# A change to a kernel

A Trainium2 kernel in raw Bass. Each change is traced through the code before it is run; then its result is given, and at the end why.

## The inputs

From the reference program:

~~~python
D_MODEL = 1024
BATCH = 1
SEQ = 512
DEPTH = 1
DEC_BATCH = 8
DEC_SEQ = 4
PAST_LEN = 4096
PAGE_SIZE = 128
MLA_HEADS = 8
QK_NOPE = 64
QK_ROPE = 32
V_HEAD = 64
Q_LORA = 256
KV_LORA = 128
FOX_HEADS = 8
FOX_HEAD_DIM = 64
FOX_W = FOX_HEADS * FOX_HEAD_DIM
MIX_WIDTH = MLA_HEADS * V_HEAD + FOX_W
IN_SIZES = (Q_LORA, KV_LORA, QK_ROPE, FOX_W, FOX_W, FOX_W, FOX_HEADS)
N_IN = sum(IN_SIZES)
IN_SPLITS = tuple(int(v) for v in np.cumsum(IN_SIZES)[:-1])
N_GROUPS = 4
EXPERTS_PER_GROUP = 8
TOP_K = 2
D_EXPERT = 256
Q_BLOCK = 128
ROPE_THETA = 10000.0
EPS = 1e-6
NEG = -1e30
MLA_SCALE = (QK_NOPE + QK_ROPE) ** -0.5
FOX_SCALE = FOX_HEAD_DIM ** -0.5
kernel_name = "hymba_mla_fox_hier_moe_step"
~~~

The reference program's inputs, by name, type and shape:

~~~text
x_prompt: float32 [1, 512, 1024]
x_sample: float32 [8, 4, 1024]
cache_mla_latent: float32 [320, 1, 128, 128]
cache_mla_krope: float32 [320, 1, 128, 32]
cache_fox_k: float32 [320, 1, 128, 8, 64]
cache_fox_v: float32 [320, 1, 128, 8, 64]
cache_fox_logf: float32 [320, 1, 128, 8]
page_table: int32 [8, 32]
c_prompt: float32 [1, 1024]
c_sample: float32 [8, 1024]
w_ada: float32 [1, 1024, 6144]
b_ada: float32 [1, 6144]
g_pre_mix: float32 [1, 1024]
g_post_mix: float32 [1, 1024]
g_pre_ffn: float32 [1, 1024]
g_post_ffn: float32 [1, 1024]
w_in: float32 [1, 1024, 1960]
b_forget: float32 [1, 8]
g_q_lora: float32 [1, 256]
g_kv_lora: float32 [1, 128]
w_uq: float32 [1, 256, 8, 96]
w_uk: float32 [1, 8, 128, 64]
w_uv: float32 [1, 8, 128, 64]
w_o: float32 [1, 1024, 1024]
w_group_router: float32 [1, 1024, 4]
b_group_router: float32 [1, 4]
w_expert_router: float32 [1, 1024, 4, 8]
b_expert_router: float32 [1, 4, 8]
w_gate: float32 [1, 4, 8, 1024, 256]
w_up: float32 [1, 4, 8, 1024, 256]
w_down: float32 [1, 4, 8, 256, 1024]
~~~

## The kernel

This version passes the check below. Parts that the changes do not touch are left out, as marked.

~~~python
from contextlib import ExitStack
import numpy as np
import concourse.bass as bass
from concourse import mybir
F32 = mybir.dt.float32
I32 = mybir.dt.int32
U32 = mybir.dt.uint32
ALU = mybir.AluOpType
ACT = mybir.ActivationFunctionType
AX = mybir.AxisListType
P = 128
D = 1024
KD = D // P
SEQ, NB, NS = 512, 8, 4
RS = NB * NS
PT = SEQ // P
NT = PT + 1
TOK = SEQ + RS
H = 8
QL, KL, R, NOPE, VH, FD = 256, 128, 32, 64, 64, 64
# ... lines 21 to 23 left out
CJ = 4
NC = NJ // CJ
# ... lines 26 to 32 stand in the diff
YROWS = EXP * CAP + OVER * OB
EPS = 1e-6
NEG = -1e30
MLA_SCALE = (NOPE + R) ** -0.5
FOX_SCALE = FD ** -0.5
HQ = H * NS
CIN = QL + KL + R + H
def side_by_side(tab):
    at, where, parts = 0, {}, []
    for name, a in tab.items():
# ... lines 43 to 45 left out
    return np.concatenate(parts, axis=1), where
def constants():
    p = np.arange(P)
    tab = {}
# ... lines 50 to 60 left out
    half = R // 2
# ... lines 62 to 76 left out
    m[:HQ] = np.tile(np.where(np.arange(NS)[None, :] <= (np.arange(HQ) % NS)[:, None], 0.0, NEG), (1, 2))
# ... lines 78 to 80 left out
    tab["sel_prompt"] = m
    m = np.zeros((P, RS))
    m[1:1 + NB] = np.arange(NB)[:, None] == r[None, :] // NS
    tab["sel_sample"] = m
    tab["quarter"] = (p % QPP)[:, None]
    tab["first8"] = np.tile(8.0 - np.arange(8), (P, 1))
    return side_by_side(tab)
def moe_constants():
    p = np.arange(P)
    tab = {}
# ... lines 91 to 96 stand in the diff
        self.at = {n: i for i, n in enumerate(names)}
        self.per = [(len(names) + 1) // 2, len(names) // 2]
    def bank(self, name):
        return self.at[name] % 2
# ... lines 101 to 108 left out
def layer(nc, a, o, cst, where, hs_rows, y_rows, cst2, where2):
    U = Units(LOOP_UNITS)
    with ExitStack() as ctx:
        ps = ctx.enter_context(nc.psum_tensor("ps", [P, 4096], F32))
        used = [0]
        def region(n):
            used[0] += n
            return ctx.enter_context(nc.sbuf_tensor(f"region{used[0]}", [P, n], F32))
        def sb(n, at=None):
            r, off = at or (region(n), 0)
            return r[:, off:off + n]
        def plus(at, n):
            return at[0], at[1] + n
        def split(v, **k):
            (key, n), = k.items()
            return v.rearrange(f"p (a {key}) -> p a {key}", **k)
        s = {}
        def sem(name):
            if name not in s:
                s[name] = ctx.enter_context(nc.semaphore(name))
            return s[name]
        def bank(i, n=512):
            return ps[:, 512 * i:512 * i + n]
# ... lines 132 to 136 left out
        HT0 = (region(KD * TOK), 0)
# ... lines 138 to 153 left out
        fkTs = split(sb(4 * RS), b=RS)
# ... lines 155 to 162 stand in the diff
        st = sb(40)
        idx = sb(NB * (NC + 1) + 16)
        SCR = (region(52900 - used[0]), 0)
        ring = [split(sb(4096, plus(SCR, 4096 * i)), b=512) for i in range(3)]
        R2 = plus(SCR, 3 * 4096)
        mod = sb(6 * D, R2)
        xn = [sb(D, plus(R2, 6144)), sb(D, plus(R2, 7168))]
        zc = split(sb(NT * CIN, R2), b=CIN)
        cqT = split(sb(2 * TOK, plus(R2, 2120)), b=TOK)
        wuq = split(sb(2 * 768, plus(R2, 3208)), b=768)
# ... lines 173 to 187 left out
        slot = [split(sb(2048, plus(SCR, 2048 * i)), b=512) for i in range(4)]
# ... lines 189 to 223 left out
        wo = split(sb(KD * D, SCR), b=D)
        gb = sb(D, plus(SCR, 8192))
        gbs = sb(D, plus(SCR, 9216))
        yt = [sb(D, plus(SCR, 10240)), sb(D, plus(SCR, 11264))]
        xn2 = [sb(D, plus(SCR, 12288)), sb(D, plus(SCR, 13312))]
        wr = split(sb(KD * 36, plus(SCR, 14336)), b=36)
        rt0 = plus(SCR, 14336 + 288)
        lg = split(sb(NT * 36, rt0), b=36)
        rtmp = [sb(NT * 8, plus(rt0, 340 + 40 * i)) for i in range(8)]
        EW = plus(SCR, 15400)
# ... lines 234 to 250 stand in the diff
        placei = split(krT4[:, 20:20 + 2 * NT], b=NT).bitcast(U32)
# ... lines 252 to 254 left out
        ybase = [krT4[:, 432 + EXP * q:432 + EXP * (q + 1)] for q in range(2)]
# ... lines 256 to 263 stand in the diff
        def zdst(i, t):
# ... lines 265 to 267 left out
        def _(sp):
            sp.dma_start(ctab, cst).then_inc(sem("const_in"), 16)
            sp.dma_start(c9[0:1, :], a["c_prompt"]).then_inc(sem("c_in"), 16)
            sp.dma_start(c9[1:1 + NB, :], a["c_sample"]).then_inc(sem("c_in"), 16)
            w_ada = a["w_ada"][0].rearrange("(k p) n -> p k n", p=P)
            for n in range(12):
# ... lines 274 to 276 left out
                if n == 0:
                    sp.dma_start(b9[0:9, :], a["b_ada"].broadcast_to([9, 6 * D])).then_inc(sem("g_in"), 16)
                    for i, nme in enumerate(names):
                        sp.dma_start(g9[0:9, i, :], a[nme].broadcast_to([9, D])).then_inc(sem("g_in"), 16)
                    for ap, nme in ((gq, "g_q_lora"), (gkv, "g_kv_lora"), (bfg, "b_forget"), (brt[:, 0:NG], "b_group_router")):
                        sp.dma_start(ap, a[nme].broadcast_to([P, ap.shape[1]])).then_inc(sem("vec_in"), 16)
                    sp.dma_start(brt[:, NG:36], a["b_expert_router"].rearrange("l g e -> l (g e)").broadcast_to([P, 32])).then_inc(sem("vec_in"), 16)
# ... lines 284 to 288 left out
            for i in range(4):
# ... lines 290 to 293 left out
                    sp.dma_start(ring[0][:, :, head:CIN], w_in[:, :, head + 3 * FW:head + 3 * FW + H]).then_inc(sem("ring0"), 16)
# ... lines 295 to 308 stand in the diff
                sp.dma_start(o["p_" + nme][0, 0].rearrange("(t p) h d -> p t (h d)", p=P), zf[:, 0:PT, c0:c0 + FW]).then_inc(sem("rows_out"), 16)
                sp.dma_start(o["s_" + nme].rearrange("b l s h d -> (b l s) (h d)"), zf[0:RS, PT, c0:c0 + FW]).then_inc(sem("rows_out"), 16)
            sp.wait_ge(sem("rows_ready"), 3)
            for nme, v in (("ckv", ckvn), ("kr", krn), ("lf", lfn)):
                sp.dma_start(o["p_" + nme][0, 0].rearrange("(t p) n -> p t n", p=P), v[:, 0:PT, :]).then_inc(sem("rows_out"), 16)
# ... lines 314 to 320 stand in the diff
                sp.dma_start(cnew[0:NS, :], o["s_ckv"][bass.ds(b, 1), 0].rearrange("b s n -> (b s) n")).then_inc(sem("new_in"), 16)
# ... lines 322 to 334 left out
            def load_expert(e, q, done):
                for src, dst in ((wg, wgu[q][:, :, 0:F]), (wu, wgu[q][:, :, F:2 * F]), (wd, wdn[q][:, :, :])):
                    sp.dma_start(dst, src[bass.ds(e, 1)].rearrange("e p k f -> (e p) k f")).then_inc(done, 16)
# ... lines 338 to 342 left out
            with sp.Fori(1, EXP // 4) as i:
                for q in range(4):
                    sp.wait_ge(sem("down"), 4 * i + q - 3)
# ... lines 346 to 348 left out
            with sp.If(flag > 0):
                sp.wait_ge(sem("down"), EXP)
                for m in range(OVER):
                    if m:
                        sp.wait_ge(sem("down"), EXP + 2 * m)
                    e = sp.value_load(olisti[0:1, m:m + 1], min_val=0, max_val=EXP - 1)
                    load_expert(e, 0, sem("ew_in0"))
# ... lines 356 to 364 stand in the diff
            sp.dma_start(o["y_prompt"][0].rearrange("(t p) n -> p t n", p=P), x[:, 0:PT, :]).then_inc(sem("y_out"), 16)
            sp.dma_start(o["y_sample"].rearrange("b s n -> (b s) n"), x[0:RS, PT, :]).then_inc(sem("y_out"), 16)
            sp.wait_ge(sem("y_out"), 32)
        @block.gpsimd
        def _(pool):
            pool.memset(x[:, PT, :], 0.0).then_inc(sem("x_zeroed"), 1)
            pool.memset(zero, 0.0).then_inc(sem("zeroed"), 1)
            ptab = idx[:, NB * (NC + 1):NB * (NC + 1) + NB].bitcast(I32)
# ... lines 373 to 380 left out
            pool.tensor_scalar(basef, basef, float(QPP), C["quarter"], ALU.mult, ALU.add).then_inc(sem("idx"), 1)
# ... lines 382 to 385 left out
            for c in range(NC):
                pool.tensor_scalar(c_idx[:, c * NB:(c + 1) * NB], basef, float(NC), float(c), ALU.mult, ALU.add).then_inc(sem("idx"), 1)
# ... lines 388 to 397 left out
            def gather(dst, rows_, index, done):
                pool.indirect_dma_start(out=dst, out_offset=None, in_=rows_,
                                        in_offset=bass.IndirectOffsetOnAxis(ap=index, axis=0)).then_inc(done, 16)
# ... lines 401 to 403 left out
            for b in range(NB):
# ... lines 405 to 408 left out
                for n in range(2 * NC):
# ... lines 410 to 415 left out
                    if m >= 0:
                        mb, mn_ = m // (2 * NC), m % (2 * NC)
                        if mn_ < NC:
                            last = ("k", mn_ * CJ + CJ - 1)
                            pool.wait_ge(sem(f"t_ready{U.bank(last)}"), U.before(last, mb) + 1)
# ... lines 421 to 423 left out
                    gather(flat(slot[n % 4]), fk_rows if n < NC else fv_rows,
                           c_idx[:, c * NB + b:c * NB + b + 1], sem(f"slot{n % 4}"))
            pool.wait_ge(sem("mixT_d"), PT)
            pool.wait_ge(sem("mixT_a"), PT)
# ... lines 428 to 436 stand in the diff
                for j in range(2):
                    pool.indirect_dma_start(out=hs_rows, in_=h2r[t][0:rows[t], :], in_offset=None,
# ... lines 439 to 449 stand in the diff
                pool.wait_ge(sem("h_ps"), EXP)
# ... lines 451 to 463 stand in the diff
                for j in range(2):
                    gather(pair[t % 2][j][0:rows[t], :], y_rows, placei[0:rows[t], j, t:t + 1], sem(f"pair_in{t % 2}"))
        @block.scalar
        def _(act):
            act.wait_ge(sem("c_in"), 32)
            act.activation(cs9[0:9, :], c9[0:9, :], ACT.Silu).then_inc(sem("cs"), 1)
            def norm_stats(v):
                for t in range(NT):
                    if t:
                        act.wait_ge(sem("sq"), NT * v + t)
                    act.activation(ps[:, 0:D], x[:, t, :], ACT.Square, accum_out=st[:, t:t + 1]).then_inc(sem("sq"), 1)
# ... lines 475 to 488 left out
            for n in range(0, 20, 2):
# ... lines 490 to 494 left out
                act.activation(d, bank(n % 4)[0:rows[t], 0:d.shape[1]], ACT.Copy).then_inc(sem("z_a"), 1)
# ... lines 496 to 506 left out
            act.wait_ge(sem("forget_d"), 2)
# ... lines 508 to 514 stand in the diff
                def took(name):
                    return sem(f"t_taken{U.bank(name)}"), 1
                def k_copy(j):
# ... lines 518 to 521 left out
                    act.activation(kTs[:, (c % 2) * CJ + j % CJ, :], tb, ACT.Copy).then_inc(*took(("k", j)))
                def lat_copy(c):
                    tb = take(("lat", c))
                    act.wait_ge(sem("mla_scored"), b * NC + max(c - 1, 0))
                    act.activation(latTs[c % 2], tb, ACT.Copy).then_inc(*took(("lat", c)))
                def exps(k, dst):
# ... lines 528 to 533 left out
                    act.activation(PN[0:HQ, NS * k:NS * k + NS], SN[0:HQ, k, :], ACT.Exp, bias=bia[0:HQ, k:k + 1],
                                   scale=sc, accum_out=smn[0:HQ, k:k + 1]).then_inc(sem(f"exp{k}"), 1)
# ... lines 536 to 542 left out
                def pt_copy(m):
# ... lines 544 to 547 left out
                    act.activation(ptp[m % 2][:, 0:n], tb[:, 0:n], ACT.Copy).then_inc(*took(("pt", m)))
                def half_copy(name, dst, done):
                    tb = take(name)
                    act.wait_ge(sem(done), b)
                    act.activation(dst, tb, ACT.Copy).then_inc(*took(name))
                for j in range(0, NJ, 2):
                    k_copy(j)
                    if j == 8:
                        act.wait_ge(sem("p_scored"), 8 * b)
                        act.activation(qa_h, qabsT[:, bass.ds(b, 1), 0:SEQ].rearrange("p a n -> p (a n)"), ACT.Copy).then_inc(sem("p_staged"), 1)
# ... lines 558 to 587 left out
            act.wait_ge(sem("p_exp"), 8 * NB)
            act.wait_ge(sem("p_o"), 8 * NB)
            act.drain().then_inc(sem("loop_done"), 1)
            for t in range(PT):
                act.wait_ge(sem("mixT_ps"), 2 * t + 1)
                act.activation(hT[:, 0:4, t * P:(t + 1) * P], split(bank(2 * (t % 2)), b=P), ACT.Copy).then_inc(sem("mixT_a"), 1)
# ... lines 594 to 606 left out
            for t in range(NT):
                act.wait_ge(sem("h2_ps"), t + 1)
                act.activation(h2r[t][0:rows[t], 0:512], hbank(t)[0:rows[t], 0:512], ACT.Copy).then_inc(sem("h2_a"), 1)
# ... lines 610 to 612 left out
            act.activation(rtmp[3], rtmp[3], ACT.Exp).then_inc(sem("router_a"), 1)
            def act_step(n):
# ... lines 615 to 621 stand in the diff
                    act.wait_ge(sem("a_taken"), n)
                act.activation(act_s[:, :, :], split(bank(3, 2 * P), b=P)[:, :, 0:CAP], ACT.Silu).then_inc(sem("silu"), 1)
# ... lines 624 to 634 stand in the diff
                    act_out(q - 1, q - 1)
                act_gate(q)
            with act.Fori(1, EXP // 4) as i:
# ... lines 638 to 640 left out
                    act_gate(4 * i + q)
            act_out(EXP - 1, 3)
# ... lines 643 to 659 stand in the diff
                act.wait_ge(sem("ysum"), t + 1)
# ... lines 661 to 664 left out
        def _(pe):
            def mm(out, l, r, start=True, stop=True):
                return pe.matmul(out, l, r, start=start, stop=stop, skip_group_check=True)
            def tr(out, in_):
                return pe.transpose(out, in_, ident[0:in_.shape[0], 0:in_.shape[0]])
# ... lines 670 to 786 left out
            for h in range(H):
                l = tr(tb[:, h * RS:(h + 1) * RS], qrrep[0:RS, h, :])
            done(l)
# ... lines 790 to 796 stand in the diff
                def given(name, l):
# ... lines 798 to 802 left out
                def k_rows(j):
                    tb = give(("k", j))
                    for p in range(4):
                        l = tr(tb[:, p * P:(p + 1) * P], slot[j // CJ % 4][:, j % CJ, p * P:(p + 1) * P])
# ... lines 807 to 823 left out
                def new_scores():
# ... lines 825 to 828 left out
                    mm(misc[0:HQ, NS:2 * NS], qr_b[0:R, :], krn_b[0:R, :], False, True).then_inc(sem("sn_ps"), 1)
# ... lines 830 to 1036 left out
            pe.wait_ge(sem("mixTs"), 2)
# ... lines 1038 to 1068 left out
            cnt_ps = split(bank(3)[:, 0:(NT + 1) * EXP], b=EXP)
            for t in range(NT + 1):
                for u in range(min(t + 1, NT)):
                    w = C["negtri"][:, 0:P] if u == t else C["negtri"][:, P:2 * P]
                    l = mm(cnt_ps[:, t, :], w, both[:, u, :], u == 0, u == min(t, NT - 1))
            l.then_inc(sem("cnt_ps"), 1)
            pe.wait_ge(sem("routing"), 2)
            tr(bank(2)[:, 0:P], over).then_inc(sem("over_ps"), 1)
            pe.wait_ge(sem("routing"), 3)
            mm(bank(2)[:, P:P + 1], C["negtri"][:, 0:P], overT[:, 0:1])
            mm(bank(2)[:, 2 * P:3 * P], overT, C["negtri"][:, 0:P]).then_inc(sem("over_ps"), 1)
            pe.wait_ge(sem("routing"), 4)
# ... lines 1081 to 1105 stand in the diff
            def step_down(n, q):
# ... lines 1107 to 1112 stand in the diff
                pe.wait_ge(sem(f"ew_in{q}"), 48 * i + 48)
                pe.wait_ge(sem("h_taken"), n + 1)
                if not first:
                    pe.wait_ge(sem("gu_taken"), n)
                gate_up(q).then_inc(sem("gu"), 1)
                if not last:
                    step_rows(n + 1, (q + 1) % 4)
                if not first:
                    step_down(n - 1, (q - 1) % 4)
                pe.wait_ge(sem("gu_taken"), n + 1)
# ... lines 1123 to 1126 left out
            for q in range(4):
                step(0, q, first=q == 0)
            with pe.Fori(1, EXP // 4 - 1) as i:
                for q in range(4):
                    step(i, q)
            for q in range(4):
                step(EXP // 4 - 1, q, last=q == 3)
            step_down(EXP - 1, 3)
            pe.wait_ge(sem("olist"), 1)
# ... lines 1136 to 1143 stand in the diff
                    gate_up(0).then_inc(sem("gu"), 1)
                    pe.wait_ge(sem("gu_taken"), EXP + n + 1)
                    act_T().then_inc(sem("a_ps"), 1)
# ... lines 1147 to 1154 stand in the diff
        def _(dve):
            link = [0]
            def then(ins):
                link[0] += 1
                ins.then_inc(sem("dve_chain"), 1)
                dve.wait_ge(sem("dve_chain"), link[0])
            tt, ts, cp, stt = dve.tensor_tensor, dve.tensor_scalar, dve.tensor_copy, dve.scalar_tensor_tensor
            dve.wait_ge(sem("csT_ps"), 1)
            cp(csT[:, :, :], split(bank(4, KD * 16), b=16)[:, :, 0:9]).then_inc(sem("csT"), 1)
            dve.wait_ge(sem("g_in"), 80)
            for n in range(12):
                dve.wait_ge(sem("ring_used"), n + 1)
                tt(mod[0:9, n * 512:(n + 1) * 512], bank(6 + n % 2)[0:9, :], b9[0:9, n * 512:(n + 1) * 512], ALU.add).then_inc(sem("mod_taken"), 1)
            dve.wait_ge(sem("mod_taken"), 12)
            for v in range(2):
                m = mod[0:9, (3 * v + 1) * D:(3 * v + 2) * D]
                stt(m, m, 1.0, g9[0:9, 2 * v, :], ALU.add, ALU.mult).then_inc(sem("mod_rows"), 1)
                tt(G[0:9, v * D:(v + 1) * D], mod[0:9, (3 * v + 2) * D:(3 * v + 3) * D], g9[0:9, 2 * v + 1, :], ALU.mult).then_inc(sem("G_rows"), 1)
# ... lines 1173 to 1177 left out
            def norm_modulate(v, xb):
                dve.wait_ge(sem("sq"), NT * v + NT)
                ts(st[:, 0:NT], st[:, 0:NT], 1.0 / D, EPS, ALU.mult, ALU.add).then_inc(sem("ms"), 1)
# ... lines 1181 to 1184 left out
                for t in range(NT + 1):
                    if t < NT:
                        if t >= 2:
                            dve.wait_ge(sem("xn_used"), NT * v + t - 1)
                        ts(xb[t % 2], x[:, t, :], st[:, 5 + t:6 + t], None, ALU.mult).then_inc(sem("xn"), 1)
                    if t >= 1:
                        m = t - 1
                        dve.wait_ge(sem("xn_used"), NT * v + m + 1)
                        if m < PT:
                            for k in range(KD // 2, KD):
                                ts(hT[:, k, m * P:(m + 1) * P], hbank(m)[:, k * P:(k + 1) * P], modT[:, 16 * v + 8 + k, 0:1],
                                   modT[:, 16 * v + k, 0:1], ALU.mult, ALU.add).then_inc(sem(f"hT_d{v}"), 1)
                        else:
                            src = split(hbank(m), b=P)[:, :, 0:RS].rearrange("p k (b s) -> p k b s", s=NS)
                            dst = hT[:, :, SEQ:TOK].rearrange("p k (b s) -> p k b s", s=NS)
# ... lines 1200 to 1288 left out
            for t in range(NT):
# ... lines 1290 to 1297 left out
                then(tt(s2, s2, t3[2], ALU.add))
            cp(qrrep[0:RS, :, :].rearrange("p h (r n) -> p h r n", r=4), q4[0:RS, PT].unsqueeze(2).broadcast_to([RS, H, 4, R])).then_inc(sem("repeated"), 1)
# ... lines 1300 to 1303 left out
            then(dve.memset(qd, 0.0))
# ... lines 1305 to 1311 stand in the diff
                    loc[0] += 1
# ... lines 1313 to 1323 left out
                ts(diag[0:64, :, 0:4], fqTs[0:64, :, bass.ds(b * NS, NS)], FOX_SCALE, None, ALU.mult).then_inc(sem("q_staged"), 1)
                ts(diag[64:128, :, 4:8], fqTs[64:128, :, bass.ds(b * NS, NS)], FOX_SCALE, None, ALU.mult).then_inc(sem("q_staged"), 1)
                cp(split(qa_b, b=NS), qabsT[:, :, bass.ds(b * NS + SEQ, NS)]).then_inc(sem("q_staged"), 1)
                cp(split(qr_b, b=NS), qrT4s[:, :, bass.ds(b * NS, NS)]).then_inc(sem("q_staged"), 1)
                cp(krn_b[0:R, :], krTs[0:R, bass.ds(b * NS, NS)]).then_inc(sem("q_staged"), 1)
                cp(ncum_b[0:H, :], ncumN[0:H, bass.ds(b * NS, NS)]).then_inc(sem("q_staged"), 1)
                dve.wait_ge(sem("p_scored"), 8 * b)
                tt(fkTa[64:64 + H, :], ncumT[64:64 + H, :], ident[64:64 + H, bass.ds(b + 64, 1)].broadcast_to([H, SEQ]), ALU.mult).then_inc(sem("fk_cum"), 1)
# ... lines 1332 to 1344 left out
                def max_all(k):
# ... lines 1346 to 1349 left out
                    cp(split(mx4[0:1, 160 * k:160 * k + P], b=HQ), mx.unsqueeze(1).broadcast_to([1, 4, HQ])).then_inc(sem(f"mx{k}"), 1)
# ... lines 1351 to 1414 left out
                dve.tensor_reduce(m2[:, 1:2], ps[:, 1024:2048], AX.X, ALU.max).then_inc(sem("max1"), 1)
# ... lines 1416 to 1432 left out
                cp(pnT[0:NS, :], tb[0:NS, 0:2 * HQ]).then_inc(*took("pn"))
# ... lines 1434 to 1446 left out
                ts(Osb[:, 0:P], bank(6)[:, 0:P], rin[:, 0:1], None, ALU.mult).then_inc(sem("osb"), 1)
# ... lines 1448 to 1453 stand in the diff
                        ins = cp(mixTs[64 * h2:64 * h2 + 64, p, bass.ds(b * NS, NS)], tb[64 * h2:64 * h2 + 64, at:at + NS])
# ... lines 1455 to 1458 left out
                cp(olT[:, :, bass.ds(b * NS, NS)], split(tb[:, 0:HQ], b=NS)).then_inc(*took("om"))
                assert loc[0] == PER, loc[0]
            dve.wait_ge(sem("p_o"), 8 * NB)
# ... lines 1462 to 1464 left out
            cp(hT[:, 0:4, SEQ:TOK], split(bank(7)[:, 0:4 * RS], b=RS)).then_inc(sem("mixTs"), 1)
            cp(hT[:, 4:8, SEQ:TOK], mixTs[:, :, :]).then_inc(sem("mixTs"), 1)
# ... lines 1467 to 1469 left out
            def gates(v):
                dve.wait_ge(sem("gb_ps"), v + 1)
                cp(gb, ps[:, 2048:3072]).then_inc(sem("gb"), 1)
                cp(gbs[0:RS, :], ps[0:RS, 3072:4096]).then_inc(sem("gb"), 1)
# ... lines 1474 to 1476 left out
            for t in range(NT):
# ... lines 1478 to 1480 left out
                ts(st[0:r, 20 + t:21 + t], st[0:r, 20 + t:21 + t], 1.0 / D, EPS, ALU.mult, ALU.add).then_inc(sem("row_ms"), 1)
# ... lines 1482 to 1484 left out
                tt(x[0:r, t, :], x[0:r, t, :], yt[0][0:r, :], ALU.add).then_inc(sem("x1_done"), 1)
            dve.wait_ge(sem("x1_done"), NT)
            norm_modulate(1, xn2)
            for t in range(NT):
                dve.wait_ge(sem("h2_ps"), t + 1)
                cp(h2r[t][0:rows[t], 512:D], hbank(t)[0:rows[t], 512:D]).then_inc(sem("h2_d"), 1)
# ... lines 1491 to 1517 left out
            for g in range(NG):
                dst = es if g == 0 else t8
# ... lines 1520 to 1523 left out
            tt(es, es, v5.unsqueeze(2).broadcast_to([P, NT, NE]), ALU.subtract).then_inc(sem("router_d"), 1)
# ... lines 1525 to 1544 left out
            tt(both[:, :, :], pick[0][:, :, :], pick[1][:, :, :], ALU.add).then_inc(sem("routing"), 1)
            dve.wait_ge(sem("cnt_ps"), 1)
            cnt_ps = split(bank(3)[:, 0:(NT + 1) * EXP], b=EXP)
            then(ts(place[:, :, :], cnt_ps[:, 0:NT, :], -1.0, -1.0, ALU.mult, ALU.add))
            for k in range(1, KB):
                then(ts(over[:, (k - 1) * EXP:k * EXP], cnt_ps[:, NT, :], -1.0 - CAP - OB * (k - 1), None, ALU.is_le))
            dve.sem_inc(sem("routing"), 1)
            dve.wait_ge(sem("over_ps"), 1)
            cp(overT, bank(2)[:, 0:P]).then_inc(sem("routing"), 1)
            dve.wait_ge(sem("over_ps"), 2)
# ... lines 1555 to 1560 stand in the diff
            for k in range(1, KB):
                first = CAP + OB * (k - 1)
                then(ts(ybase[1], bank(2)[:, 2 * P + (k - 1) * EXP:2 * P + k * EXP], float(OB), float(EXP * CAP + OVER * OB - first), ALU.mult, ALU.add))
                then(tt(ybase[0], ybase[1], ybase[0], ALU.subtract))
                then(ts(scr32[:, :, :], place[:, :, :], float(first), None, ALU.is_ge))
                then(tt(scr32[:, :, :], scr32[:, :, :], ybase[0].unsqueeze(1).broadcast_to([P, NT, EXP]), ALU.mult))
                then(tt(yplace[:, :, :], yplace[:, :, :], scr32[:, :, :], ALU.add))
                then(cp(ybase[0], ybase[1]))
            ts(osel, osel, C2["over_expert"], None, ALU.mult).then_inc(sem("routing"), 1)
            for j in range(2):
                then(tt(scr32[:, :, :], pick[j][:, :, :], yplace[:, :, :], ALU.mult))
                then(dve.tensor_reduce(placef[:, j, :], scr32[:, :, :], AX.X, ALU.add))
            dve.wait_ge(sem("over_ps"), 3)
# ... lines 1574 to 1600 stand in the diff
                for n in range(2 * OVER):
                    dve.wait_ge(sem("h_ps"), EXP + n + 1)
# ... lines 1603 to 1608 stand in the diff
                r = rows[t]
# ... lines 1610 to 1613 left out
                then(ts(ysum[t % 2][0:r, :], pair[t % 2][0][0:r, :], wsel[0:r, 0, t:t + 1], None, ALU.mult))
                stt(ysum[t % 2][0:r, :], pair[t % 2][1][0:r, :], wsel[0:r, 1, t:t + 1], ysum[t % 2][0:r, :], ALU.mult, ALU.add).then_inc(sem("ysum"), 1)
                dve.wait_ge(sem("row_sq"), NT + t + 1)
                ts(st[0:r, 30 + t:31 + t], st[0:r, 30 + t:31 + t], 1.0 / D, EPS, ALU.mult, ALU.add).then_inc(sem("row_ms"), 1)
# ... lines 1618 to 1622 left out
                tt(x[0:r, t, :], x[0:r, t, :], yt[0][0:r, :], ALU.add).then_inc(sem("y_done"), 1)
# ... lines 1624 to 1634 left out
def kernel(**inputs):
# ... lines 1636 to 1650 left out
    hs_rows = nc.dram_tensor("hs_rows", (YROWS, D), _mybir.dt.float32, kind="Internal").ap()
    y_rows = nc.dram_tensor("y_rows", (YROWS, D), _mybir.dt.float32, kind="Internal").ap()
# ... lines 1653 to 1658 left out
~~~

## The check

Each version is built for the chip and then run in the instruction-level simulator with its race detector on. The run must end, and the outputs must be finite and agree with the reference within bounds. A version can fail by a data race, a semaphore race, a deadlock, NaN or inf, wrong values, a read of memory that it has not written, or a refusal by the build. The simulator fills memory that was never written with NaN and refuses most reads of bytes that still belong to an earlier tile.

## Change 1, to the kernel above

~~~diff
--- before.py
+++ after.py
@@ -26,7 +26,9 @@
 QPP = PAGE // NJ
 NG, NE, F = 4, 8, 256
 EXP = NG * NE
-CAP = 64
+CAP = 96
+SIDE = CAP // 32
+GW, DW = 2 * F * SIDE // 4, D * SIDE // 4
 OB = 128
 KB = 1 - (CAP - TOK) // OB
 OVER = 2 * TOK // (CAP + 1)
@@ -91,6 +93,8 @@
     tab["first_row"] = np.tile(CAP * np.arange(EXP), (P, 1))
     tab["over_expert"] = (p % EXP)[:, None]
     tab["ranks"] = np.tile(OVER - np.arange(OVER), (P, 1))
+    tab["slot"] = CAP * np.arange(EXP)[None, :] + p[:, None]
+    tab["minus_row"] = -1.0 * np.minimum(p, CAP)[:, None]
     return side_by_side(tab)
 class Units:
     def __init__(self, names):
@@ -155,8 +159,9 @@
         qrT4s = split(sb(H * RS), b=RS)
         ncumT = sb(SEQ)
         ncumN = sb(RS)
-        olT = split(sb(H * RS), b=RS)
-        mixTs = split(sb(4 * RS), b=RS)
+        OL0 = (region((H + 4) * RS), 0)
+        olT = split(sb(H * RS, OL0), b=RS)
+        mixTs = split(sb(4 * RS, plus(OL0, H * RS)), b=RS)
         vec = sb(QL + KL + H + 36)
         gq, gkv = vec[:, 0:QL], vec[:, QL:QL + KL]
         bfg, brt = vec[:, QL + KL:QL + KL + H], vec[:, QL + KL + H:]
@@ -234,17 +239,18 @@
         wgu = [split(sb(KD * 2 * F, at), b=2 * F) for at in (ZF0, QA0, SCR, plus(SCR, 6144))]
         wdn = [split(sb(2 * D, at), b=D) for at in (plus(ZF0, 4096), EW, plus(SCR, 4096), plus(SCR, 10240))]
         hg = [sb(D, plus(EW, 2048)), sb(D, plus(EW, 3072))]
-        gu_s, act_s = sb(F, plus(EW, 4096)), split(sb(2 * CAP, plus(EW, 4352)), b=CAP)
-        actT = split(sb(2 * CAP, plus(EW, 4480)), b=CAP)
+        gu_s, act_s = sb(GW, plus(EW, 4096)), split(sb(2 * CAP, plus(EW, 4480)), b=CAP)
+        actT = split(sb(2 * CAP, plus(EW, 4672)), b=CAP)
         hgT = split(sb(KD * CAP, HT0), b=CAP)
-        ysb = [sb(512, plus(HT0, D)), sb(512, plus(HT0, D + 512))]
+        ysb = [sb(D, plus(HT0, D)), sb(D, plus(HT0, 2 * D))]
         h2r = [sb(D, plus(ZF0, 6144)), hg[0], hg[1], xn2[0], xn2[1]]
-        zero = sb(512, plus(SCR, 20480))
+        zero = sb(320, OL0)
         pair = [[sb(D, plus(ZF0, D * (2 * q + j))) for j in range(2)] for q in range(2)]
         ysum = [sb(D, plus(ZF0, 4 * D)), sb(D, plus(ZF0, 5 * D))]
         qflat = qr.rearrange("p t n -> p (t n)")
         pick = [split(qflat[:, 160 * j:160 * j + 160], b=EXP) for j in range(2)]
         both, place, yplace, scr32 = [split(qflat[:, 160 * j:160 * j + 160], b=EXP) for j in range(2, 6)]
+        slotf, sloti = qflat[:, 960:960 + EXP], qflat[:, 1000:1000 + EXP].bitcast(U32)
         moe_tab = ncumT[:, 0:cst2.shape[1]]
         C2 = {k: moe_tab[:, at:at + n] for k, (at, n) in where2.items()}
         placef = split(krT4[:, 0:2 * NT], b=NT)
@@ -256,8 +262,8 @@
         olistf = krT4[:, 204:204 + OVER + 1]
         olisti = krT4[:, 224:224 + OVER + 1].bitcast(I32)
         KIND_F, KIND_M = 0, 1
-        h_blocks = hs_rows.rearrange("(c p) (h n) -> c h p n", p=CAP, h=2)
-        y_blocks = y_rows.rearrange("(c p) (h n) -> c h p n", p=CAP, h=2)
+        h_over = hs_rows[EXP * CAP:YROWS, :].rearrange("(c p) n -> c p n", p=OB)
+        y_over = y_rows[EXP * CAP:YROWS, :].rearrange("(c p) n -> c p n", p=OB)
         block = ctx.enter_context(nc.Block())
         rows = [P] * PT + [RS]
         names = ["g_pre_mix", "g_post_mix", "g_pre_ffn", "g_post_ffn"]
@@ -295,14 +301,15 @@
                 else:
                     at = head + (i - 1) * FW
                     sp.dma_start(ring[n % 3][:, :, :], w_in[:, :, at:at + FW]).then_inc(sem(f"ring{n % 3}"), 16)
-            sp.wait_ge(sem("zeroed"), 1)
-            for q in range(8):
-                sp.dma_start(hs_rows.rearrange("(p c) (h n) -> p (c h) n", p=P, h=2)[:, 8 * q:8 * q + 8, :],
-                             zero.unsqueeze(1).broadcast_to([P, 8, 512])).then_inc(sem("hs_zero"), 16)
             sp.wait_ge(sem("modT"), 1)
             sp.dma_start(wuq[:, :, :], a["w_uq"][0].rearrange("(k p) h n -> p k (h n)", p=P)).then_inc(sem("wu_in"), 16)
             sp.dma_start(wuk[:, :, :], a["w_uk"][0].rearrange("h c n -> c h n")).then_inc(sem("wu_in"), 16)
             sp.dma_start(wuv[:, :, :], a["w_uv"][0].rearrange("h c v -> c h v")).then_inc(sem("wu_in"), 16)
+            sp.wait_ge(sem("zeroed"), 1)
+            for rows_d in (hs_rows, y_rows):
+                every = YROWS * D // P // 320
+                sp.dma_start(rows_d.rearrange("(p c) n -> p (c n)", p=P).rearrange("p (c n) -> p c n", n=320),
+                             zero.unsqueeze(1).broadcast_to([P, every, 320])).then_inc(sem("hs_zero"), 16)
             sp.wait_ge(sem("z_d"), 10)
             sp.wait_ge(sem("z_a"), 10)
             for k, (nme, c0) in enumerate((("fk", FW), ("fv", 2 * FW))):
@@ -314,7 +321,7 @@
                 sp.dma_start(o["s_" + nme].rearrange("b l s n -> (b l s) n"), v[0:RS, PT, :]).then_inc(sem("rows_out"), 16)
             sp.wait_ge(sem("rows_out"), 160)
             sp.wait_ge(sem("prep_done"), 3)
-            with sp.Fori(0, NB) as b:
+            for b in range(NB):
                 sp.wait_ge(sem("pv_done0"), b)
                 sp.wait_ge(sem("pv_done1"), b)
                 sp.dma_start(vnew[0:NS, :], o["s_fv"][bass.ds(b, 1), 0].rearrange("b s h d -> (b s) (h d)")).then_inc(sem("new_in"), 16)
@@ -356,9 +363,9 @@
                     for half in range(2):
                         n = 2 * m + half
                         sp.wait_ge(sem("y_taken"), EXP + n + 1)
-                        for h in range(2):
-                            sp.dma_start(y_blocks[EXP + n, h], ysb[0][64 * h:64 * h + 64, :]).then_inc(sem("y_out0"), 16)
-                        sp.wait_ge(sem("y_out0"), 16 * EXP + 32 * (n + 1))
+                        sp.wait_ge(sem("y_edge"), EXP + n + 1)
+                        sp.dma_start(y_over[m, half * (OB - CAP):half * (OB - CAP) + CAP, :], ysb[0][0:CAP, :]).then_inc(sem("y_out0"), 16)
+                        sp.wait_ge(sem("y_out0"), 8 * EXP + 16 * (n + 1))
                 sp.drain()
             sp.nop().then_inc(sem("over_done"), 1)
             sp.wait_ge(sem("y_done"), NT)
@@ -428,9 +435,10 @@
             pool.memset(x[:, PT, :], 0.0).then_inc(sem("x_zeroed"), 1)
             pool.wait_ge(sem("placed"), 1)
             pool.tensor_copy(placei[:, :, :], placef[:, :, :]).then_inc(sem("placei"), 1)
+            pool.tensor_copy(sloti, slotf).then_inc(sem("placei"), 1)
             pool.tensor_copy(olisti, olistf).then_inc(sem("olist"), 1)
-            pool.wait_ge(sem("placei"), 1)
-            pool.wait_ge(sem("hs_zero"), 128)
+            pool.wait_ge(sem("placei"), 2)
+            pool.wait_ge(sem("hs_zero"), 32)
             pool.wait_ge(sem("h2_a"), NT)
             pool.wait_ge(sem("h2_d"), NT)
             for t in range(NT):
@@ -439,11 +447,21 @@
                                             out_offset=bass.IndirectOffsetOnAxis(ap=placei[0:rows[t], j, t:t + 1], axis=0)
                                             ).then_inc(sem("scattered"), 16)
             pool.wait_ge(sem("scattered"), 32 * NT)
+            def slot_rows(n):
+                return bass.IndirectOffsetOnAxis(ap=sloti[0:CAP, n:n + 1], axis=0)
+            def rows_load(n):
+                pool.indirect_dma_start(out=hg[n % 2][0:CAP, :], out_offset=None, in_=hs_rows, in_offset=slot_rows(n),
+                                        bounds_check=EXP * CAP - 1, oob_is_err=False).then_inc(sem(f"hg_in{n % 2}"), 16)
+            for n in range(2):
+                rows_load(n)
             for n in range(EXP):
-                if n >= 2:
-                    pool.wait_ge(sem("h_ps"), n - 1)
-                for h in range(2):
-                    pool.dma_start(hg[n % 2][CAP * h:CAP * h + CAP, 0:512], h_blocks[n, h]).then_inc(sem(f"hg_in{n % 2}"), 16)
+                if n + 2 < EXP:
+                    pool.wait_ge(sem("h_ps"), n + 1)
+                    rows_load(n + 2)
+                pool.wait_ge(sem("y_taken"), n + 1)
+                pool.wait_ge(sem("y_edge"), n + 1)
+                pool.indirect_dma_start(out=y_rows, in_=ysb[n % 2][0:CAP, :], in_offset=None, out_offset=slot_rows(n),
+                                        bounds_check=EXP * CAP - 1, oob_is_err=False).then_inc(sem(f"y_out{n % 2}"), 16)
             pool.wait_ge(sem("olist"), 1)
             flag = pool.value_load(olisti[0:1, OVER:OVER + 1], min_val=0, max_val=OVER)
             with pool.If(flag > 0):
@@ -451,13 +469,13 @@
                 for n in range(2 * OVER):
                     if n:
                         pool.wait_ge(sem("h_ps"), EXP + n)
-                    for h in range(2):
-                        pool.dma_start(hg[0][CAP * h:CAP * h + CAP, 0:512], h_blocks[EXP + n, h]).then_inc(sem("hg_in0"), 16)
-                    pool.wait_ge(sem("hg_in0"), 16 * EXP + 32 * (n + 1))
+                    first = n % 2 * (OB - CAP)
+                    pool.dma_start(hg[0][0:CAP, :], h_over[n // 2, first:first + CAP, :]).then_inc(sem("hg_in0"), 16)
+                    pool.wait_ge(sem("hg_in0"), 8 * EXP + 16 * (n + 1))
                 pool.drain()
             pool.wait_ge(sem("over_done"), 1)
-            pool.wait_ge(sem("y_out0"), 32 * (EXP // 2))
-            pool.wait_ge(sem("y_out1"), 32 * (EXP // 2))
+            pool.wait_ge(sem("y_out0"), 16 * (EXP // 2))
+            pool.wait_ge(sem("y_out1"), 16 * (EXP // 2))
             for t in range(NT):
                 if t >= 2:
                     pool.wait_ge(sem("paired"), t - 1)
@@ -508,7 +526,7 @@
             act.activation(tmp[1].rearrange("p a b -> p (a b)")[:, 0:NT * H], tmp[1].rearrange("p a b -> p (a b)")[:, 0:NT * H], ACT.Ln).then_inc(sem("forget_a"), 1)
             act.wait_ge(sem("prep_done"), 3)
             act.wait_ge(sem("rows_out"), 160)
-            with act.Fori(0, NB) as b:
+            for b in range(NB):
                 def take(name):
                     act.wait_ge(sem(f"t_ready{U.bank(name)}"), U.before(name, b) + 1)
                     return bank(4 + U.bank(name))
@@ -615,7 +633,7 @@
                 act.wait_ge(sem("gu"), n + 1)
                 if not (isinstance(n, int) and n == 0):
                     act.wait_ge(sem("a_ps"), n)
-                act.activation(gu_s, bank(2, F), ACT.Copy).then_inc(sem("gu_taken"), 1)
+                act.activation(gu_s, bank(2, GW), ACT.Copy).then_inc(sem("gu_taken"), 1)
             def act_gate(n):
                 act.wait_ge(sem("a_ps"), n + 1)
                 if not (isinstance(n, int) and n == 0):
@@ -624,11 +642,10 @@
             def act_out(n, q):
                 act.wait_ge(sem("down"), n + 1)
                 if not (isinstance(n, int) and n < 2):
-                    act.wait_ge(sem(f"y_out{q % 2}"), (n - q % 2) * 16)
-                act.activation(ysb[q % 2], bank(4), ACT.Copy).then_inc(sem("y_taken"), 1)
-                act.wait_ge(sem("y_taken"), n + 1)
-                for h in range(2):
-                    act.dma_start(y_blocks[bass.ds(n, 1), h].rearrange("c p n -> (c p) n"), ysb[q % 2][64 * h:64 * h + 64, :]).then_inc(sem(f"y_out{q % 2}"), 16)
+                    act.wait_ge(sem(f"y_out{q % 2}"), (n - q % 2) * 8)
+                y_main(ysb[q % 2]).then_inc(sem("y_taken"), 1)
+            def y_main(dst):
+                return act.activation(split(dst[0:CAP, 0:DW], b=DW // 2), split(ps[0:CAP, 2048:3072], b=512)[:, :, 0:DW // 2], ACT.Copy)
             for q in range(4):
                 act_step(q)
                 if q:
@@ -643,17 +660,17 @@
             act.wait_ge(sem("olist"), 1)
             flag = act.value_load(olisti[0:1, OVER:OVER + 1], min_val=0, max_val=OVER)
             with act.If(flag > 0):
-                act.wait_ge(sem("y_out1"), 32 * (EXP // 2))
-                act.wait_ge(sem("y_out0"), 32 * (EXP // 2))
+                act.wait_ge(sem("y_out1"), 16 * (EXP // 2))
+                act.wait_ge(sem("y_out0"), 16 * (EXP // 2))
                 for n in range(2 * OVER):
                     act.wait_ge(sem("gu"), EXP + n + 1)
-                    act.activation(gu_s, bank(2, F), ACT.Copy).then_inc(sem("gu_taken"), 1)
+                    act.activation(gu_s, bank(2, GW), ACT.Copy).then_inc(sem("gu_taken"), 1)
                     act.wait_ge(sem("a_ps"), EXP + n + 1)
                     act.activation(act_s[:, :, :], split(bank(3, 2 * P), b=P)[:, :, 0:CAP], ACT.Silu).then_inc(sem("silu"), 1)
                     act.wait_ge(sem("down"), EXP + n + 1)
                     if n:
-                        act.wait_ge(sem("y_out0"), 16 * EXP + 32 * n)
-                    act.activation(ysb[0], bank(4), ACT.Copy).then_inc(sem("y_taken"), 1)
+                        act.wait_ge(sem("y_out0"), 8 * EXP + 16 * n)
+                    y_main(ysb[0]).then_inc(sem("y_taken"), 1)
                 act.drain()
             for t in range(NT):
                 r = rows[t]
@@ -790,7 +807,7 @@
             pe.wait_ge(sem("prep_ps"), cnt[0])
             pe.drain().then_inc(sem("prep_done"), 1)
             pe.wait_ge(sem("prep_done"), 3)
-            with pe.Fori(0, NB) as b:
+            for b in range(NB):
                 def give(name):
                     pe.wait_ge(sem(f"t_taken{U.bank(name)}"), U.before(name, b))
                     return bank(4 + U.bank(name))
@@ -1081,25 +1098,32 @@
             mm(bank(2)[:, 0:OVER], C["negtri"][:, P:2 * P], osel).then_inc(sem("over_ps"), 1)
             pe.wait_ge(sem("placed"), 1)
             def rows_T(q2):
-                for j in range(4):
-                    l = tr(ps[:, j * P:(j + 1) * P], hg[q2][:, j * P:(j + 1) * P])
+                for k in range(KD):
+                    l = tr(ps[:, k * P:(k + 1) * P], hg[q2][:, k * P:(k + 1) * P])
                 return l
             def gate_up(q):
                 for k in range(KD):
-                    mm(bank(2)[0:CAP, 0:F], hgT[:, k, :], wgu[q][:, k, 0:F], k == 0, k == KD - 1)
-                    l = mm(bank(2)[CAP:2 * CAP, 0:F], hgT[:, k, :], wgu[q][:, k, F:2 * F], k == 0, k == KD - 1)
+                    for g in range(SIDE):
+                        mm(bank(2)[HQ * g:HQ * g + HQ, 0:GW], hgT[:, k, HQ * g:HQ * g + HQ], wgu[q][:, k, 0:GW], k == 0, k == KD - 1)
+                    for g in range(SIDE):
+                        l = mm(bank(2)[CAP:P, g * P:(g + 1) * P], hgT[:, k, HQ * g:HQ * g + HQ], wgu[q][:, k, GW:2 * F], k == 0 and g == 0, k == KD - 1)
                 return l
             def act_T():
-                for k in range(2):
+                for k in range(SIDE):
                     l = tr(bank(3)[:, k * P:(k + 1) * P], gu_s[:, k * P:(k + 1) * P])
                 return l
             def down(q):
                 for k in range(2):
                     for half in range(2):
-                        l = mm(bank(4)[CAP * half:CAP * half + CAP, :], actT[:, k, :], wdn[q][:, k, half * 512:half * 512 + 512], k == 0, k == 1)
+                        for g in range(SIDE):
+                            mm(bank(4 + half)[HQ * g:HQ * g + HQ, 0:DW // 2], actT[:, k, HQ * g:HQ * g + HQ],
+                               wdn[q][:, k, half * (DW // 2):(half + 1) * (DW // 2)], k == 0, k == 1)
+                    for g in range(SIDE):
+                        l = mm(bank(4 + g // 2)[CAP:P, g % 2 * F:g % 2 * F + F], actT[:, k, HQ * g:HQ * g + HQ],
+                               wdn[q][:, k, DW:D], k == 0 and g % 2 == 0, k == 1)
                 return l
             def step_rows(n, q):
-                pe.wait_ge(sem(f"hg_in{q % 2}"), (n - q % 2) * 16 + 32)
+                pe.wait_ge(sem(f"hg_in{q % 2}"), (n - q % 2) * 8 + 16)
                 if not (isinstance(n, int) and n == 0):
                     pe.wait_ge(sem("h_taken"), n)
                 rows_T(q % 2).then_inc(sem("h_ps"), 1)
@@ -1107,6 +1131,7 @@
                 pe.wait_ge(sem("a_taken"), n + 1)
                 if not (isinstance(n, int) and n == 0):
                     pe.wait_ge(sem("y_taken"), n)
+                    pe.wait_ge(sem("y_edge"), n)
                 down(q).then_inc(sem("down"), 1)
             def step(i, q, first=False, last=False):
                 n = 4 * i + q
@@ -1136,8 +1161,9 @@
             flag = pe.value_load(olisti[0:1, OVER:OVER + 1], min_val=0, max_val=OVER)
             with pe.If(flag > 0):
                 pe.wait_ge(sem("y_taken"), EXP)
+                pe.wait_ge(sem("y_edge"), EXP)
                 for n in range(2 * OVER):
-                    pe.wait_ge(sem("hg_in0"), 16 * EXP + 32 * (n + 1))
+                    pe.wait_ge(sem("hg_in0"), 8 * EXP + 16 * (n + 1))
                     rows_T(0).then_inc(sem("h_ps"), 1)
                     pe.wait_ge(sem("h_taken"), EXP + n + 1)
                     pe.wait_ge(sem("ew_in0"), 12 * EXP + 48 * (n // 2 + 1))
@@ -1147,8 +1173,10 @@
                     pe.wait_ge(sem("a_taken"), EXP + n + 1)
                     down(0).then_inc(sem("down"), 1)
                     pe.wait_ge(sem("y_taken"), EXP + n + 1)
+                    pe.wait_ge(sem("y_edge"), EXP + n + 1)
                 pe.drain()
             pe.wait_ge(sem("y_taken"), EXP)
+            pe.wait_ge(sem("y_edge"), EXP)
             pe.wait_ge(sem("over_done"), 1)
             gate_rows(1)
         @block.vector
@@ -1305,7 +1333,7 @@
             then(dve.memset(fqTa[64:64 + H, :], 1.0))
             dve.drain().then_inc(sem("prep_done"), 2)
             dve.wait_ge(sem("rows_out"), 160)
-            with dve.Fori(0, NB) as b:
+            for b in range(NB):
                 loc = [0]
                 PER = CHAIN_PER
                 def nxt(ins):
@@ -1448,6 +1476,8 @@
                 ts(Osb[:, P:2 * P], bank(6)[:, P:2 * P], rin[:, 1:2], None, ALU.mult).then_inc(sem("osb"), 1)
                 p_out(7)
                 tb = take("of")
+                if b == 0:
+                    dve.wait_ge(sem("hs_zero"), 32)
                 for p in range(4):
                     for h2 in range(2):
                         at = HQ * p + (2 * p + h2) * NS
@@ -1555,6 +1585,8 @@
             then(ts(rank, bank(2)[:, P:P + 1], -1.0, None, ALU.mult))
             dve.wait_ge(sem("routing"), 3)
             then(ts(osel, C2["ranks"], rank, overT[:, 0:1], ALU.is_equal, ALU.mult))
+            then(ts(slotf, cnt_ps[:, NT, :], C2["minus_row"], None, ALU.is_ge))
+            then(stt(slotf, slotf, 8192.0, C2["slot"], ALU.mult, ALU.add))
             rb = C2["first_row"].unsqueeze(1).broadcast_to([P, NT, EXP])
             then(tt(yplace[:, :, :], rb, place[:, :, :], ALU.add))
             then(cp(ybase[0], C2["first_row"]))
@@ -1574,27 +1606,39 @@
             then(ts(olistf[:, 0:OVER], bank(2)[:, 0:OVER], -1.0, None, ALU.mult))
             dve.tensor_reduce(olistf[:, OVER:OVER + 1], over, AX.X, ALU.add).then_inc(sem("placed"), 1)
             def rows_in():
-                return cp(hgT.rearrange("p (h j) n -> p j h n", h=2), ps[:, 0:512].rearrange("p (j h n) -> p j h n", j=4, h=2))
+                return cp(hgT[:, :, :], split(ps[:, 0:D], b=P)[:, :, 0:CAP])
             def act_in():
-                return tt(actT[:, :, :], act_s[:, :, :], split(bank(3, 2 * P), b=P)[:, :, CAP:2 * CAP], ALU.mult)
-            def dve_step(n, last=False):
+                up = split(bank(3, GW), b=P)
+                tt(actT[:, 0, :], act_s[:, 0, :], up[:, 2, 0:CAP], ALU.mult)
+                return tt(split(actT[:, 1, :], b=HQ), split(act_s[:, 1, :], b=HQ), up[:, :, CAP:P], ALU.mult)
+            def y_sides(dst):
+                for g in range(SIDE):
+                    l = cp(dst[HQ * g:HQ * g + HQ, DW:D], bank(4 + g // 2)[CAP:P, g % 2 * F:g % 2 * F + F])
+                return l
+            def y_edge(n, q):
+                dve.wait_ge(sem("down"), n + 1)
+                if not (isinstance(n, int) and n < 2):
+                    dve.wait_ge(sem(f"y_out{q % 2}"), (n - q % 2) * 8)
+                y_sides(ysb[q % 2]).then_inc(sem("y_edge"), 1)
+            def dve_step(n, q, last=False):
                 if not last:
                     dve.wait_ge(sem("gu"), n + 1)
                     dve.wait_ge(sem("h_ps"), n + 2)
                     rows_in().then_inc(sem("h_taken"), 1)
+                if not (isinstance(n, int) and n == 0):
+                    y_edge(n - 1, (q - 1) % 4)
                 dve.wait_ge(sem("silu"), n + 1)
-                if not (isinstance(n, int) and n == 0):
-                    dve.wait_ge(sem("down"), n)
                 act_in().then_inc(sem("a_taken"), 1)
             dve.wait_ge(sem("h_ps"), 1)
             rows_in().then_inc(sem("h_taken"), 1)
             for q in range(4):
-                dve_step(q)
+                dve_step(q, q)
             with dve.Fori(1, EXP // 4 - 1) as i:
                 for q in range(4):
-                    dve_step(4 * i + q)
+                    dve_step(4 * i + q, q)
             for q in range(4):
-                dve_step(EXP - 4 + q, last=q == 3)
+                dve_step(EXP - 4 + q, q, last=q == 3)
+            y_edge(EXP - 1, 3)
             dve.wait_ge(sem("olist"), 1)
             flag = dve.value_load(olisti[0:1, OVER:OVER + 1], min_val=0, max_val=OVER)
             with dve.If(flag > 0):
@@ -1603,6 +1647,12 @@
                     rows_in().then_inc(sem("h_taken"), 1)
                     dve.wait_ge(sem("silu"), EXP + n + 1)
                     act_in().then_inc(sem("a_taken"), 1)
+                    dve.wait_ge(sem("down"), EXP + n + 1)
+                    if n:
+                        dve.wait_ge(sem("y_out0"), 8 * EXP + 16 * n)
+                    else:
+                        dve.wait_ge(sem("y_out0"), 16 * (EXP // 2))
+                    y_sides(ysb[0]).then_inc(sem("y_edge"), 1)
                 dve.drain()
             gates(1)
             for t in range(NT):
~~~

### Trace

1. The diff, in order.
 - Sizes: CAP 64→96, SIDE=3, GW=384, DW=768. Derived: KB stays 5, OVER becomes 1088//97=11, YROWS becomes 3072+1408=4480.
 - `moe_constants`: adds `slot` and `minus_row`.
 - `OL0`: one region for olT and mixTs; `zero` moves onto it.
 - MoE buffers: gu_s, act_s, actT, ysb resized; slotf/sloti in qflat 960..1031; h_over/y_over views.
 - SP: zero DMAs move and also cover y_rows; hs_zero total becomes 32.
 - Attention loops: Fori becomes `range(NB)` on SP, ACT, PE, DVE.
 - Pool: indirect row loads and y scatters with bounds 3071.
 - ACT: `y_main`, no DMA. PE: rows_T in banks 0-1, gate_up in bank 2, act_T in bank 3, down in banks 4-5. DVE: `act_in`, `y_sides`, new semaphore y_edge.
 - Overflow path: halves of 96 rows.

2. Space. OL0 is 12*32=384 floats, equal to the 256+128 it replaces, so `region(52900 - used[0])` is unchanged. The new EW tail ends at 4672+192=4864, or SCR+20264; the old `zero` reached SCR+20992. hgT ends at 768 and ysb at 3072 of HT0's 4352. The table in ncumT is 32+1+11+32+1=77 columns of 512. olistf ends at 216, before olisti at 224. These fit. qr's length is left out.

3. Zeroing. 4480*1024/128=35840=112*320, so the view divides exactly. Two DMAs give hs_zero 32, matching both new waits. Can DVE overwrite `zero` (olT plus the first 64 columns of mixTs) during the DMA? `if b == 0: dve.wait_ge(sem("hs_zero"), 32)` stands before the mixTs copies, and the olT copy follows on the same engine. SP issues the DMAs before the attention loop, so this wait makes no cycle. Closed for the printed writes.

4. Unrolled loops. `bass.ds(b, 1)` and waits such as `8 * b` accept integers; Pool's printed loop already uses integer b. The new DVE wait is not counted in loc, so `assert loc[0] == PER` is unaffected. Lines inside the bodies that are left out cannot be judged.

5. Slot table. `place = -cnt - 1` shows that cnt_ps holds negative counts, and row NT holds minus the total. `is_ge` with `-min(p, CAP)` is 1 when p >= count. For count 34, p=33 gives 0 and slot 96e+33; p=34 gives 8192 plus that, above 3071, and is skipped. slotf is chained before "placed", Pool copies it to sloti, and `wait_ge(sem("placei"), 2)` covers the copy. cnt_ps in bank 3 lives until act_T, which follows PE's "placed" wait.

6. Does a skipped row leave unwritten memory in hg? hg[0] is h2r[1] and hg[1] is h2r[2]; both have rows[t]=128 and receive columns 0:512 from ACT and 512:D from DVE. So all 128 partitions are finite, including 96..127, which rows_T also transposes. `wait_ge(sem("scattered"), 32 * NT)` ends the scatter reads before the first load. Stale rows yield results that the same slot indices drop on the way out. Rows of y_rows never scattered are zero anyway.

7. gate_up. Quadrants 0-2 each hold one group, columns 0:384, with start at k=0. Quadrant 3 (partitions 96:128) holds three groups at columns 0, 128, 256, with start only at k=0, g=0. The Trainium skill says that a start clears the whole bank in the quadrants written and that a later write without start overwrites where bits are clear. Thus g=1,2 overwrite at k=0 and add at k=1..7; other quadrants keep their bits. The skill allows column tiles at 0/32/64/96. ACT's copy of all 128×384 meets written data only.

8. Layout through act_T. Blocks 0 and 1, columns 0:96, are gate features 0:256; block 2 is up 0:128. Columns 96:128 of blocks 0,1,2 are up 128:256 for tokens 0:32, 32:64, 64:96. `act_in` uses `up[:, 2, 0:CAP]` for half 0 and `up[:, :, CAP:P]`, shape [P,3,32], for half 1. Correct. Its first tt carries no increment; DVE is in order and does not start the next op until the pipe is empty, so the second's a_taken covers both.

9. down. The side loop is outside `half`, inside k. Quadrant 3: g=0 starts bank 4 at columns 0:256, g=1 takes 256:512 without start, g=2 starts bank 5. At k=1 all add. `y_main` takes rows 0:96, 384 columns from each bank, into 0:768; `y_sides` takes partitions 96:128 into rows 32g, columns 768:1024. All 1024 columns of 96 rows are written before the scatter, which waits for y_taken and y_edge.

10. Bank conflict: may ACT in `y_main` and DVE in `y_sides` read bank 4 together? ACT touches quadrants 0-2, DVE quadrant 3. The Trainium skill's PSUM page reports different quadrants of a bank as clean. PE's next down waits for both counts. In bank 3, `act_in` follows silu; in bank 2, gate_up waits for gu_taken. Closed.

11. Counts. hg_in: n=0→16, n=1→(1-1)*8+16=16, n=2→32, n=31→256; each parity gets 16 loads of 16. y_out before reuse: n=2→16, n=3→16, n=16→128, n=31→240. DVE's symbolic call at n=4 is y_edge(3,3): (3-1)*8=16. The last is the separate y_edge(31,3). Final waits of 256 agree. Loads on one parity are separated by the h_ps wait, and scatters by the ysb reuse wait, so no count is filled by a later DMA.

12. Deadlock? PE step n needs load n+1 for step_rows before issuing down(n-1). Pool issues load n+1 in trip n-1, after scatter n-2, which needs down(n-2), issued in PE step n-1. For n=10: load 11 follows scatter 8; down(8) is in step 9; DVE's y_edge(8) is in dve_step(9), after rows_in(10), whose h_ps 11 was issued earlier in step 9. No cycle. First trip: loads 0 and 1 precede all y waits. Last trip: n+2 is out of range, and y_edge(31) closes Pool's wait.

13. Overflow. Halves cover rows 0:96 and 32:128; the shared rows carry equal values, and SP waits for 8*EXP+16*(n+1) after each store, so stores are serial. DVE and ACT wait for 256 before reusing ysb[0], and PE waits for y_edge. The counts are consistent.

14. y scatters n and n+1 may be in flight together on y_rows. Their in-bounds rows lie in separate blocks of 96, so their bytes are disjoint; y_rows zeroing is ordered by Pool's hs_zero wait, and the pair gathers wait for both y_out totals.

15. Forecast: no fault was found. The riskiest access is the partial load of hg, closed by the h2r aliases that fill all 128 partitions; next is the shared reading of banks 4-5, closed by disjoint quadrants. Remaining doubt lies in left-out lines and the builder's treatment of outputs at partition 96. A pass is expected.

Verdict before the run: it passes the check (chance of passing: 77 in 100).

### Result

The version passed the check.

## Why change 1 passed

A near version failed with a data race:

~~~text
PsumBankConflict: PSUM bank conflict (core 0): PE WRITE(ps) and the earlier DVE READ(ps) both use PSUM bank 4, partitions 96-127, and nothing orders them: the earlier instruction is DVE instruction #1304 and engine PE is only synchronized with DVE instructions through #1302.
Prior Instruction I-15980 : DVE TensorCopy out=[dt.float32@region11665_set+142080:[[4352, 32], [1, 256]]] in=[dt.float32@ps_set+395520:[[4096, 32], [1, 256]]] 
[cut]
~~~

From that version to this one:

~~~diff
--- before.py
+++ after.py
@@ -1177,4 +1177,5 @@
                 pe.drain()
             pe.wait_ge(sem("y_taken"), EXP)
+            pe.wait_ge(sem("y_edge"), EXP)
             pe.wait_ge(sem("over_done"), 1)
             gate_rows(1)
~~~

The easiest place to break is PE's reuse of bank 4 after the expert loop. `y_edge(EXP - 1, 3)` makes DVE run `y_sides(ysb[1])`, reading `bank(4 + g // 2)[CAP:P, ...]`. PE then runs `gate_rows(1)`; its body is left out, but `gates` reads `ps[:, 2048:3072]` and `ps[0:RS, 3072:4096]`, so its output includes bank 4. `y_taken` counts ACT's reads only, so `pe.wait_ge(sem("y_edge"), EXP)` after the If is what orders DVE's read before PE's write. The matching wait inside `pe.If(flag > 0)` runs only on overflow.

The near version lacks exactly that line. Its message names a DVE copy on bank 4, partitions 96-127. Source 395520 is 96*4096 + 2048 + 256: bank 4, column 256, g=1. Destination 142080 is 32*4352 + 2816, and 2816 is 2048 + 768: `ysb[1]`, row 32, column DW. The overflow path uses only `ysb[0]`, so this is an odd trip of the main loop, likely n=31. PE's instruction is not printed, but the added wait alone removes the fault, and `gate_rows(1)` is the only PE work after it.

The rule, one bank and quadrant by two engines needs an order, stands in the message and in the Trainium skill's PSUM page. In the kernel before the change only ACT emptied bank 4, so `y_taken` sufficed.

On a chip. No chip run of this version is shown, and a pass in the simulator leaves that open.

The trace in hindsight. The forecast was right. Steps 9 to 13 carried it, but the closing of bank 4 is incomplete: step 10 covers "PE's next down waits for both counts" and stops there, and `gate_rows(1)` is never examined. Step 8 gives a false reason where it says DVE "does not start the next op until the pipe is empty": the Trainium skill calls that drain a start-to-start gap, not a data-visibility fence, and says an op that is not held starts earlier. Its conclusion, that the second's a_taken covers both, is not refuted: the run passed with it, and the message above counts DVE's order cumulatively, "through #1302". The recounted sums hold, among them 77 columns, 112*320, 256 and 240. The run settles for the simulator the doubts over left-out lines (qr's length, loop bodies) and outputs at partition 96. Step 4 rested on left-out bodies.

To carry over. When a second engine is given part of the emptying of a PSUM bank, check every later writer of that bank, including the first one after the loop and after a conditional block, for a wait that covers the new engine's reads as well as the old one's.
